# A change to a kernel

A Trainium2 kernel in Tile for eight cores. Each change is traced through the code before it is run; then its result is given, and at the end why.

## The inputs

From the reference program:

~~~python
D_MODEL = 1024
BATCH = 1
SEQ = 256
DEPTH = 2
N_META = 16
N_EVEN = (DEPTH + 1) // 2
N_ODD = DEPTH // 2
EPS = 1e-6
CONV_CH = D_MODEL // 2
CONV_WIDTH = 31
SB_HEADS = 8
SB_HEAD_DIM = 64
SB_WIDTH = SB_HEADS * SB_HEAD_DIM
Q_BLOCK = 128
EVEN_IN = 2 * CONV_CH + 3 * SB_WIDTH
EVEN_MIX = CONV_CH + SB_WIDTH
LRU_WIDTH = 1408
LRU_BLOCKS = 16
LRU_BLOCK_DIM = LRU_WIDTH // LRU_BLOCKS
LRU_CONV_WIDTH = 4
LRU_C = 8.0
D_FF = 2688
N_EXPERTS = 8
TOP_K = 2
D_FF_EXPERT = 3584
kernel_name = 'hybrid_conv_stickbreak_rglru_moe'
~~~

The reference program's inputs, by name, type and shape, before any split over the cores:

~~~text
x: bfloat16 [1, 256, 1024]
meta_tokens: bfloat16 [16, 1024]
mix_norm_even: bfloat16 [1, 1024]
w_in_even: bfloat16 [1, 1024, 2560]
conv_w: bfloat16 [1, 31, 512]
conv_b: bfloat16 [1, 512]
conv_ln_g: bfloat16 [1, 512]
conv_ln_b: bfloat16 [1, 512]
q_norm_g: bfloat16 [1, 64]
k_norm_g: bfloat16 [1, 64]
w_out_even: bfloat16 [1, 1024, 1024]
ffn_norm_even: bfloat16 [1, 1024]
ffn_w_gate: bfloat16 [1, 1024, 2688]
ffn_w_up: bfloat16 [1, 1024, 2688]
ffn_w_down: bfloat16 [1, 2688, 1024]
mix_norm_odd: bfloat16 [1, 1024]
w_in_odd: bfloat16 [1, 1024, 2816]
lru_conv_w: bfloat16 [1, 4, 1408]
lru_conv_b: bfloat16 [1, 1408]
gate_r_w: bfloat16 [1, 16, 88, 88]
gate_r_b: bfloat16 [1, 1408]
gate_i_w: bfloat16 [1, 16, 88, 88]
gate_i_b: bfloat16 [1, 1408]
lru_lambda: bfloat16 [1, 1408]
w_out_odd: bfloat16 [1, 1408, 1024]
ffn_norm_odd: bfloat16 [1, 1024]
router_w: bfloat16 [1, 1024, 8]
moe_w_gate: bfloat16 [1, 8, 1024, 3584]
moe_w_up: bfloat16 [1, 8, 1024, 3584]
moe_w_down: bfloat16 [1, 8, 3584, 1024]
~~~

## The kernel

This version passes the check below. Parts that the changes do not touch are left out, as marked.

~~~python
import numpy as np
import ml_dtypes
import concourse.bass as bass
from concourse import mybir
AF = mybir.ActivationFunctionType
ALU = mybir.AluOpType
BF = mybir.dt.bfloat16
F32 = mybir.dt.float32
I32 = mybir.dt.int32
EPS = 1e-6
GROUPS = [list(range(8))]
ALL = ("core_a", "core_b", "hbm")
LNEXP = "natural_log_exp_and_others"
T = 272
NT = 34
CAP = 256
def input_shard_spec():
    return {
        "conv_w": (None, None, ALL),
        "conv_b": (None, ALL),
        "ffn_w_gate": (None, None, ALL),
        "ffn_w_up": (None, None, ALL),
        "ffn_w_down": (None, ALL, None),
# ... lines 24 to 35 left out
def _constants():
# ... lines 37 to 45 left out
    cols["iota"] = np.broadcast_to(np.arange(CAP)[None], (128, CAP)).astype(np.float32)
    cols["valid"] = ((p < NT) & ~((p < 16) & (np.arange(8)[None] == 0))).astype(np.float32)
# ... lines 48 to 50 left out
    for k, v in cols.items():
        off[k] = (o, v.shape[1])
        o += v.shape[1]
        arrays.append(v)
    return off, np.concatenate(arrays, axis=1).astype(ml_dtypes.bfloat16), np.eye(128).astype(ml_dtypes.bfloat16)
def kernel(tc, ins, outs):
    nc = tc.nc
    sy, ac, ve, po, pe = nc.sync, nc.scalar, nc.vector, nc.gpsimd, nc.tensor
    out = outs[0]
    pid = nc.partition_id()
    SYNC = mybir.DependencyInfo(mybir.DependencyClass.Sync, mybir.DependencyReason.DATA)
    off, carr, iarr = _constants()
    ctab = nc.inline_tensor(carr, name="ctab")
    itab = nc.inline_tensor(iarr, name="itab")
    def after(late, early):
        tc.add_manual_dep(late.ins, early.ins.name, SYNC, reason="pace")
    with (
        tc.sbuf_pool(name="cst", bufs=1) as cst,
        tc.sbuf_pool(name="big", bufs=1) as big,
        tc.psum_pool(name="ps", bufs=7) as psp,
        tc.psum_pool(name="pw", bufs=1) as pswarm,
        tc.manual_schedule(),
    ):
        def bank(dt=F32):
            return psp.tile([128, 512 if dt == F32 else 1024], dt, name="bank")
        MU, MD, R0 = 57344, 2 * 57344, 3 * 57344
        LAY = {
# ... lines 78 to 86 stand in the diff
                LAY[nm] = base
                base += (size + 31) // 32 * 32
            return base
        lay(R0, ("junk", 2048), ("sq", 544), ("rq", 1088), ("qh", 1088), ("zc", 1728), ("sp", 864), ("ww", 864),
# ... lines 91 to 101 stand in the diff
                if name in LAY:
                    return big.tile(shape, dt, name=name, offset=LAY[name])
                return cst.tile(shape, dt, name=name)
        act = wts = Arena()
        ident = cst.tile([128, 128], BF, name="ident")
        C = cst.tile([128, carr.shape[1]], BF, name="C")
        xt = act.tile([128, 3, 1024], BF, name="xt")
# ... lines 109 to 114 stand in the diff
        rwf = cst.tile([128, 8, 8], F32, name="rwf")
        def cc(name, rows=128, lo=0, n=None):
            o, w = off[name]
# ... lines 118 to 136 stand in the diff
                out=win[:, :, slot * 64:(slot + 1) * 64],
# ... lines 138 to 148 stand in the diff
            po.dma_start(out=vecB[r:r + n, 0:w_], in_=ins[nm][0].rearrange("(r c) -> r c", c=w_))
        po.dma_start(out=vecB[48:56, 0:88], in_=ins["lru_conv_w"][0].rearrange("j (b c) -> (j b) c", c=88))
        T_ = {}
        mgt, mut, mdt = [None] * 7, [None] * 7, [None] * 14
        def simple(nm, shape, view, src):
            def go():
                if nm not in T_:
                    T_[nm] = wts.tile(shape, BF, name=nm)
                return view(T_[nm]), src
            return go
        def gu(fc, kh, t):
            def go():
                lst, nm, o = ((mgt, "moe_w_gate", 0), (mut, "moe_w_up", MU))[t]
                if lst[fc] is None:
                    lst[fc] = big.tile([128, 8, 512], BF, name=f"{nm}{fc}", offset=o + fc * 8192)
                src = ins[nm][0, 0, kh * 512:(kh + 1) * 512, fc * 512:(fc + 1) * 512]
                return lst[fc][:, kh * 4:(kh + 1) * 4, :], src.rearrange("(k p) f -> p k f", p=128)
            return go
        def down(fp):
            def go():
                mdt[fp] = big.tile([128, 2, 1024], BF, name=f"md{fp}", offset=MD + fp * 4096)
                src = ins["moe_w_down"][0, 0, fp * 256:(fp + 1) * 256, :]
                return mdt[fp][:], src.rearrange("(f p) n -> p f n", p=128)
            return go
        wod, wid = ins["w_out_even"], ins["w_in_odd"]
        loads = []
        for h in range(2):
            for q in range(2):
                loads.append(simple("wo", [128, 8, 1024], lambda t, h=h, q=q: t[h * 64:(h + 1) * 64, q * 4:(q + 1) * 4, :],
                                    wod[0, h * 512 + q * 256:h * 512 + (q + 1) * 256, :].rearrange("(r p) n -> p r n", p=64)))
        for nm, inm in (("fg", "ffn_w_gate"), ("fu", "ffn_w_up")):
            loads.append(simple(nm, [128, 8, 336], lambda t: t[:], ins[inm][0].rearrange("(k p) f -> p k f", p=128)))
        loads.append(simple("fd", [112, 3, 1024], lambda t: t[:], ins["ffn_w_down"][0].rearrange("(k p) n -> p k n", p=112)))
        for h, base in ((1, 1408), (0, 0)):
            loads.append(simple("wio", [128, 8, 352], lambda t, h=h: t[:, :, h * 176:(h + 1) * 176],
                                wid[0, :, bass.ds(pid * 176 + base, 176)].rearrange("(k p) c -> p k c", p=128)))
        n_early = len(loads)
        loads.append(simple("woo", [88, 2, 1024], lambda t: t[:], ins["w_out_odd"][0].rearrange("(k p) n -> p k n", p=88)))
        loads.append(simple("gr", [88, 2, 88], lambda t: t[:], ins["gate_r_w"][0].rearrange("b i j -> i b j")))
        loads.append(simple("gi", [88, 2, 88], lambda t: t[:], ins["gate_i_w"][0].rearrange("b i j -> i b j")))
        loads.append(lambda: (rw[:], ins["router_w"][0].rearrange("(k p) e -> p k e", p=128)))
        loads += [gu(fc, kh, t) for fc in range(6) for kh in range(2) for t in range(2)]
        loads += [down(fp) for fp in (8, 9, 10, 11)]
        loads += [gu(6, kh, t) for kh in range(2) for t in range(2)]
        loads += [down(fp) for fp in (12, 13, 2, 3, 4, 5, 6, 7, 0, 1)]
        load_at = [0]
        def prefetch(n, dep):
            for i in range(n):
                if load_at[0] < len(loads):
                    o, src = loads[load_at[0]]()
                    load_at[0] += 1
                    d = sy.dma_start(out=o, in_=src)
                    if i == 0 and dep is not None:
                        after(d, dep)
        def exchange(dst, src, **pattern):
            shared = dict(shared_ins=[src], shared_outs=[dst]) if "reduce" in pattern else dict(shared_outs=[dst])
            with tc.collective(replica_groups=GROUPS, sems=1, **shared) as col:
                (recv,) = col.sems
                inc = col.remote_dma_broadcast_einops(dst, src, remote_sem=recv, **pattern)
                col.wait_inc(recv, inc, acquire=[dst])
# ... lines 209 to 216 stand in the diff
        c512 = cst.tile([64, 64], BF, name="c512")
        nones = cst.tile([128, 128], BF, name="nones")
# ... lines 219 to 228 stand in the diff
        junk2 = act.tile([128, 1024], BF, name="junk2")
        upad = act.tile([128, 304], BF, name="upad")
        vtok = act.tile([128, 3, 64], BF, name="vtok")
        xn = act.tile([128, 3, 1024], BF, name="xn")
        selw = act.tile([128, 528], BF, name="selw")
        sel = act.tile([128, 3, NT], BF, name="sel")
        ve.memset(ssq[:], 1.0)
        ve.memset(cd[:], 1.0 / 1024)
        ve.memset(c512[:], 1.0 / 512)
        ve.memset(nones[:], -1.0)
        ve.memset(upad[:], 0.0)
        ve.memset(vtok[:], 0.0)
        ve.memset(selw[:], 0.0)
# ... lines 242 to 256 stand in the diff
                o = i * T
                pe.transpose(b[:, o:o + 128], xn[:, 0, k * 128:(k + 1) * 128], idt())
                pe.transpose(b[:, o + 128:o + 256], xn[:, 1, k * 128:(k + 1) * 128], idt())
# ... lines 260 to 275 stand in the diff
        for k in range(8):
            pe.matmul(G2[:, 0:T], win[:, k, 128:256], xT[:, k, :], start=k == 0, stop=k == 7)
        sq = act.tile([128, T], BF, name="sq")
        ac.activation(sq[:], G1[:, 0:T], AF.Square)
        mq = bank()
        pe.matmul(mq[:, 0:T], cc("bd64"), sq[:], start=True, stop=True)
        vps = bank()
        for i, (o, n) in enumerate(((0, 128), (128, 128), (256, 16))):
            for k in range(8):
                pe.matmul(vps[0:n, i * 64:(i + 1) * 64], xT[:, k, o:o + n], win[:, k, 256:320], start=k == 0, stop=k == 7)
# ... lines 286 to 288 left out
        ve.tensor_scalar(out=sg[:], in0=G2[64:128, 0:T], scalar1=-40.0, scalar2=None, op0=ALU.max)
        ac.activation(sg[:], sg[:], AF.Exp, scale=-1.0)
        qh = act.tile([64, 2, T], BF, name="qh")
        ve.scalar_tensor_tensor(out=qh[:, 0, :], in0=G1[0:64, 0:T], scalar=gq8[:], in1=rq[0:64, :], op0=ALU.mult, op1=ALU.mult)
        ve.tensor_tensor(out=qh[:, 1, :], in0=G1[64:128, 0:T], in1=rq[64:128, :], op=ALU.mult)
        ac.activation(sg[:], sg[:], AF.Ln, bias=1.0)
        ac.activation(sg[:], sg[:], AF.Exp, scale=-1.0)
        zz = bank()
        W = 432
        pe.matmul(zz[:, 0:W], idt(), cc("mask"), start=True, stop=False, skip_group_check=True)
        pe.matmul(zz[:, 0:272], qh[:, 1, 0:128], qh[:, 0, :], start=False, stop=False, skip_group_check=True)
        pe.matmul(zz[:, 272:416], qh[:, 1, 128:256], qh[:, 0, 128:272], start=False, stop=False, skip_group_check=True)
        pe.matmul(zz[0:16, 416:432], qh[:, 1, 256:272], qh[:, 0, 256:272], start=False, stop=True, skip_group_check=True)
        zc = act.tile([128, W], F32, name="zc")
        sp = act.tile([128, W], BF, name="sp")
        ve.tensor_scalar(out=zc[:], in0=zz[:, 0:W], scalar1=40.0, scalar2=None, op0=ALU.min)
        ac.activation(zc[:], zc[:], AF.Exp)
        ac.activation(zc[:], zc[:], AF.Ln, bias=1.0)
        ve.tensor_tensor(out=upad[0:64, 30:30 + T], in0=G2[0:64, 0:T], in1=sg[:], op=ALU.mult)
        po.tensor_copy(out=upad[64:128, 29:29 + T], in_=upad[0:64, 30:30 + T])
        ve.tensor_copy(out=vtok[:, 0:2, :], in_=vps[:, 0:128].rearrange("p (s d) -> p s d", d=64))
        ve.tensor_copy(out=vtok[0:16, 2, :], in_=vps[0:16, 128:192])
        xo = bank()
        for m in range(8):
            for i, n in ((0, 128), (1, 128), (2, 16)):
# ... lines 314 to 331 stand in the diff
        pe.matmul(ops[64:128, 256:272], vtok[:, 2, :], ww[:, 416:432], start=False, stop=True, skip_group_check=True)
        vb = bank(BF)
        pe.transpose(vb[:, 0:64], vecB[:, :], idt(64, 64))
        ac.copy(mix[64:128, :], ops[64:128, 0:T])
# ... lines 336 to 341 stand in the diff
        warm(10)
        lm = bank()
        for r in range(8):
            pe.matmul(lm[0:64, 0:NT], c512[:], mixr[0:64, r, :], start=r == 0, stop=r == 7)
        warm(2)
        xc = act.tile([64, 8, NT], F32, name="xc")
        b1 = ve.tensor_tensor(out=xc[:], in0=mixr[0:64, :, :], in1=lm[0:64, 0:NT].unsqueeze(1).to_broadcast([64, 8, NT]), op=ALU.subtract)
        prefetch(3, b1)
        wo = T_["wo"]
        lsq = act.tile([64, 8, NT], BF, name="lsq")
        ac.activation(lsq[:], xc[:], AF.Square)
        lv = bank()
        for r in range(8):
            pe.matmul(lv[0:64, 0:NT], c512[:], lsq[:, r, :], start=r == 0, stop=r == 7)
        warm(6)
        ve.tensor_tensor(out=xc[:], in0=xc[:], in1=vTB[0:64, 24:32].unsqueeze(2).to_broadcast([64, 8, NT]), op=ALU.mult)
        lrs = act.tile([64, NT], F32, name="lrs")
        rsqrt_small(lrs[:], lv[0:64, 0:NT], lrs[:])
        ac.preload_act_table_set("silu_and_others")
        ve.tensor_tensor(out=xc[:], in0=xc[:], in1=lrs[:].unsqueeze(1).to_broadcast([64, 8, NT]), op=ALU.mult)
        ve.tensor_tensor(out=xc[:], in0=xc[:], in1=vTB[0:64, 32:40].unsqueeze(2).to_broadcast([64, 8, NT]), op=ALU.add)
        ac.activation(mixr[0:64, :, :], xc[:], AF.Silu)
        ac.preload_act_table_set(LNEXP)
        wps = bank()
# ... lines 366 to 369 left out
        ve.tensor_tensor(out=h1[:], in0=wps[:, 0:T].rearrange("p (m t) -> p m t", t=NT), in1=xown[:], op=ALU.add)
        def norm_stats(h, name):
            sq = act.tile([128, 8, NT], BF, name="sqn" + name)
            ac.activation(sq[:], h[:], AF.Square)
            st = bank()
            for m in range(8):
                pe.matmul(st[:, 0:NT], cd[:], sq[:, m, :], start=m == 0, stop=m == 7)
            rs = act.tile([128, NT], F32, name="rs" + name)
            rsqrt_small(rs[:], st[:, 0:NT], rs[:])
            return rs
        def norm(h, g0, name, dt=BF):
            hg = act.tile([128, 8, NT], F32, name="hg" + name)
            ve.tensor_tensor(out=hg[:], in0=h[:], in1=vTB[:, g0:g0 + 8].unsqueeze(2).to_broadcast([128, 8, NT]), op=ALU.mult)
            rs = norm_stats(h, name)
            hn = act.tile([128, 8, NT], dt, name="hn" + name)
            ve.tensor_tensor(out=hn[:], in0=hg[:], in1=rs[:].unsqueeze(1).to_broadcast([128, 8, NT]), op=ALU.mult)
            return hn
        def gather_all(hn, name):
            hall = act.tile([128, 8, 8, NT], BF, name="hall" + name)
# ... lines 389 to 405 stand in the diff
        po.memset(Pm[:], 0.0)
        fg, fu, fd = T_["fg"], T_["fu"], T_["fd"]
        hid = act.tile([112, 3, T], BF, name="hid")
        for f in range(3):
            gp, up = bank(), bank()
            for k in range(8):
                pe.matmul(gp[0:112, 0:T], fg[:, k, f * 112:(f + 1) * 112], hall1[:, :, k, :], start=k == 0, stop=k == 7)
            for k in range(8):
                pe.matmul(up[0:112, 0:T], fu[:, k, f * 112:(f + 1) * 112], hall1[:, :, k, :], start=k == 0, stop=k == 7)
            sl = act.tile([112, T], F32, name=f"sl{f}")
            b2 = ac.activation(sl[:], gp[0:112, 0:T], AF.Silu)
            if f == 0:
                prefetch(9, b2)
            ve.tensor_tensor(out=hid[:, f, :], in0=sl[:], in1=up[0:112, 0:T], op=ALU.mult)
        ac.preload_act_table_set(LNEXP)
        send1 = act.tile([128, 8, 8, NT], BF, name="send1")
        for m in range(8):
            dp = bank()
            for f in range(3):
                pe.matmul(dp[:, 0:T], fd[:, f, m * 128:(m + 1) * 128], hid[:, f, :], start=f == 0, stop=f == 2)
            srcv = dp[:, 0:T].rearrange("p (s t) -> p s t", t=NT)
            if m % 2 == 0:
                ve.tensor_copy(out=send1[:, :, m, :], in_=srcv)
            else:
                ac.copy(send1[:, :, m, :], srcv)
        warm(14)
        h2, b3 = reduce_to_owner(send1, h1, "2")
        prefetch(1, b3)
        hn2 = norm(h2, 8, "2")
        ac.preload_act_table_set("gelu_apprx_tanh_and_others")
        hall2 = gather_all(hn2, "2")
        warm(14)
        wio, woo, gr, gi = T_["wio"], T_["woo"], T_["gr"], T_["gi"]
        xpad = act.tile([88, 2, 3 + T], BF, name="xpad")
        po.memset(xpad[:], 0.0)
# ... lines 441 to 508 stand in the diff
            else:
                ac.copy(send2[:, :, m, :], srcv)
        warm(14)
        h3, b5 = reduce_to_owner(send2, h2, "3")
        prefetch(2, b5)
        hn3 = norm(h3, 16, "3", F32)
        hb3 = act.tile([128, 8, NT], BF, name="hb3")
        ac.copy(hb3[:], hn3[:])
        po.tensor_copy(out=rwf[:], in_=rw[:])
        lp = bank()
        for m in range(8):
            pe.matmul(lp[0:NT, 0:8], hn3[:, m, :], rwf[:, m, :], start=m == 0, stop=m == 7)
# ... lines 521 to 551 stand in the diff
        ve.tensor_tensor_scan(out=cin[:], data0=onz[:], data1=mk_[:], initial=0.0, op0=ALU.mult, op1=ALU.add)
        cex = act.tile([NT, 8], BF, name="cex")
        ve.tensor_tensor(out=cex[:], in0=cin[:], in1=mk_[:], op=ALU.subtract)
        pp = bank()
        pe.matmul(pp[0:NT, 0:8], cc("us", NT, 0, NT), mkb[:], start=True, stop=False)
        pe.matmul(pp[0:NT, 0:8], cc("ones34", NT, 0, NT), cex[:], start=False, stop=True)
        pt = bank()
        pe.matmul(pt[0:NT, 0:8], cc("ones34", NT, 0, NT), mkb[:], start=True, stop=True)
        pos = act.tile([NT, 8], F32, name="pos")
        ve.scalar_tensor_tensor(out=pos[:], in0=pp[0:NT, 0:8], scalar=1.0, in1=mk_[:], op0=ALU.add, op1=ALU.mult)
        ve.tensor_scalar(out=pos[:], in0=pos[:], scalar1=-1.0, scalar2=None, op0=ALU.add)
        cnt = act.tile([1, 4], F32, name="cnt")
        cni = act.tile([1, 4], I32, name="cni")
        ve.tensor_reduce(out=cnt[:, 0:1], in_=pt[0:1, 0:8], axis=mybir.AxisListType.X, op=ALU.add)
# ... lines 566 to 571 stand in the diff
        xcmp = act.tile([128, 8, CAP], BF, name="xcmp")
        po.memset(xcmp[:], 0.0)
        ytm = act.tile([128, 2, 1024], BF, name="ytm")
        def dyn(ap):
            return ap.shape_from_register(shr)
        MB = [bank() for _ in range(4)]
        for b_ in MB:
            ve.memset(b_[:, 0:CAP], 0.0)
        for m in range(8):
            gp = MB[m % 4]
            for r in range(8):
                pe.matmul(dyn(gp[:, 0:CAP]), htall[:, r, m * 128:(m + 1) * 128], dyn(Pm[:, r, :]), start=r == 0, stop=r == 7)
            if m % 2 == 0:
# ... lines 585 to 602 stand in the diff
                hidm.append(big.tile([128, 4, CAP], BF, name=f"hidm{fc}", offset=LAY["hidm0"] if fc == 0 else (fc - 1) * 8192))
            for k in range(8):
                pe.matmul(dyn(gp[:, 0:CAP]), mgt[fc][:, k, fo * 128:(fo + 1) * 128], dyn(xcmp[:, k, :]), start=k == 0, stop=k == 7)
            for k in range(8):
                pe.matmul(dyn(up[:, 0:CAP]), mut[fc][:, k, fo * 128:(fo + 1) * 128], dyn(xcmp[:, k, :]), start=k == 0, stop=k == 7)
            sl = act.tile([128, CAP], F32, name=f"sm{f % 2}")
# ... lines 609 to 615 stand in the diff
            for s in range(2):
                pe.transpose(yb[:, s * 128:(s + 1) * 128], yTs[m][:, s * 128:(s + 1) * 128], idt())
            ve.tensor_copy(out=ytm[:, :, m * 128:(m + 1) * 128], in_=yb[:, 0:256].rearrange("p (s d) -> p s d", s=2))
        def combine(m):
            op = bank()
            for s in range(2):
# ... lines 622 to 629 stand in the diff
                pe.matmul(dyn(yp[:, 0:CAP]), mdt[f // 2][:, f % 2, m * 128:(m + 1) * 128], dyn(hidm[f // 4][:, f % 4, :]), start=f == 0, stop=f == 27)
                if f == 8 and m >= 1:
                    scatter(m - 1)
                if f == 18 and m >= 1:
                    combine(m - 1)
                    if m == 4:
                        send_half(0)
            yTs[m] = act.tile([128, CAP], BF, name=f"yT{m % 2}")
# ... lines 638 to 647 stand in the diff
        otok = act.tile([NT, 1024], BF, name="otok")
        ve.tensor_copy(out=otok[:, 0:512], in_=tb[0:NT, 0:512])
        ac.copy(otok[:, 512:1024], tb[0:NT, 512:1024])
        otall = act.tile([NT, 8, 1024], BF, name="otall")
        exchange(otall[:], otok[:], repeat="R p f -> S p R f")
        sy.dma_start(out=out[0, 18:256, :].rearrange("(r j) d -> j r d", j=NT), in_=otall[:, 1:8, :])
        ac.dma_start(out=out[0, 0:18, :], in_=otall[16:34, 0, :])
~~~

## The check

Each version is built for the chip and then run in the instruction-level simulator with its race detector on. The run must end, and the outputs must be finite and agree with the reference within bounds. A version can fail by a data race, a semaphore race, a deadlock, NaN or inf, wrong values, a read of memory that it has not written, or a refusal by the build. The simulator fills memory that was never written with NaN and refuses most reads of bytes that still belong to an earlier tile. Tile gives a tile its slot at its first write; tiles of one tag take their slots in the order in which the code first writes them, while other ready work may be reordered; a deadlock over slots is found when the kernel is built. The race detector takes semaphore waits and drains, with what follows from them, as order. Queue order serves between TensorE's matmuls and transposes, except in the row-tile case below; on another engine it does not order a compute instruction's write after an earlier compute instruction's read, whatever the distance. It also counts as data races, when nothing orders them, two engines on one PSUM bank and 32-partition quadrant, reads included; two matmuls from different row tiles of one tiling mode into one bank and quadrant; and two Pool instructions in which different Q7 cores both read or both write the same 16 partitions, the cores being counted from each operand's start partition. A wait on an engine's compute instruction covers its earlier compute instructions. Most reads of SBUF or PSUM bytes last written under another tensor's name are refused, padding included.

## Change 1, to the kernel above

~~~diff
--- before.py
+++ after.py
@@ -78,9 +78,9 @@
             "wo": MD, "xt": MD + 16384, "win": MD + 22528, "xT": MD + 27648,
             "fg": MD + 32768, "fu": MD + 38144, "fd": MD + 43520, "wio": MD + 49664, "xn": MD + 49664,
             "woo": 49152, "junk2": 53248, "gg": 106496, "tr": 108672, "ti": 110848,
-            "htall": MD + 16384, "Pm": MD, "PG": MD + 4096,
-            "send3a": MU, "send3b": MU + 2176, "rs4a": MU + 4352, "rs4b": MU + 4896, "otok": MU + 5440,
-            "of": MU + 7488, "otall": MU + 8192,
+            "htall": MD + 16128, "Pm": MD, "PG": MD + 4096,
+            "send3a": MU, "send3b": MU + 2176, "rv4a": MU + 4352, "rv4b": MU + 6528, "otok": MU + 8704,
+            "of": MU + 10752, "otall": MU + 16384,
         }
         def lay(base, *items):
             for nm, size in items:
@@ -91,11 +91,13 @@
             ("upad", 608), ("mix", 544), ("vtok", 384), ("dw", 2048), ("sg", 1088), ("selw", 1056), ("sel", 204),
             ("mixr", 544), ("xown", 1088))
         lay(R0, ("xc", 1088), ("lsq", 544), ("lrs", 136))
+        for i in ("1", "2", "3"):
+            LAY["hg" + i], LAY["sqn" + i] = 55296, 56384
         for i in ("1", "2"):
             lay(R0, ("hall" + i, 4352), ("send" + i, 4352))
-        lay(R0 + 8704, ("hid", 1632), ("sl0", 1088), ("sl1", 1088), ("sl2", 1088))
-        lay(R0 + 8704, ("xpad", 1100), ("dl", 1408), ("xcv", 1088), ("aa", 2176), ("e2", 2176), ("yl", 1088))
-        lay(R0, ("htok", 2048), ("xcmp", 4096), ("GT", 1088), ("sm0", 1024), ("sm1", 1024), ("ytm", 4096), ("yT0", 512),
+        lay(R0 + 8704, ("hid", 1632), ("sl0", 1088), ("sl1", 1088), ("sl2", 1088), ("recv2", 4352))
+        lay(R0 + 8704, ("xpad", 1100), ("dl", 1408), ("xcv", 1088), ("aa", 2176), ("e2", 2176), ("yl", 1088), ("recv3", 4352))
+        lay(R0, ("htok", 2080), ("xcmp", 4096), ("GT", 1088), ("sm0", 1024), ("sm1", 1024), ("ytm", 4096), ("yT0", 512),
             ("yT1", 512), ("hidm0", 2048))
         class Arena:
             def tile(self, shape, dt, name):
@@ -109,6 +111,7 @@
         win = wts.tile([128, 8, 320], BF, name="win")
         vecA = cst.tile([32, 128], BF, name="vecA")
         vecB = cst.tile([64, 128], BF, name="vecB")
+        vTG = cst.tile([128, 8], F32, name="vTG")
         vTA = cst.tile([128, 32], F32, name="vTA")
         vTB = cst.tile([128, 64], F32, name="vTB")
         rw = cst.tile([128, 8, 8], BF, name="rw")
@@ -118,19 +121,20 @@
             return C[0:rows, o + lo:o + (w if n is None else lo + n)]
         def idt(rows=128, n=128):
             return ident[0:rows, 0:n]
-        po.memset(vecA[:], 0.0)
-        po.memset(vecB[:], 0.0)
+        vecG = cst.tile([8, 128], BF, name="vecG")
+        wrm = cst.tile([128, 512], BF, name="wrm")
+        EPSB = cst.tile([128, 1], F32, name="EPSB")
+        ve.memset(wrm[:], 0.0)
+        ve.memset(EPSB[:], EPS)
+        ve.memset(vecA[:], 0.0)
+        ve.memset(vecB[:], 0.0)
+        ac.dma_start(out=xt[:, 1, :], in_=ins["x"][0, 112:240, :])
+        sy.dma_start(out=xt[16:128, 0, :], in_=ins["x"][0, 0:112, :])
+        ac.preload_act_table_set(LNEXP)
         sy.dma_start(out=xt[0:16, 0, :], in_=ins["meta_tokens"][:, :])
-        sy.dma_start(out=xt[16:128, 0, :], in_=ins["x"][0, 0:112, :])
-        ac.dma_start(out=xt[:, 1, :], in_=ins["x"][0, 112:240, :])
         sy.dma_start(out=xt[0:16, 2, :], in_=ins["x"][0, 240:256, :])
-        ac.dma_start(out=ident[:], in_=itab[:, :])
-        po.dma_start(out=vecA[0:8, :], in_=ins["mix_norm_even"][0].rearrange("(r c) -> r c", c=128))
-        po.dma_start(out=vecA[8:23, :], in_=ins["conv_w"][0, 0:30, :].rearrange("(i j) c -> i (j c)", j=2))
-        po.dma_start(out=vecA[23:24, 0:64], in_=ins["conv_w"][0, 30:31, :])
-        po.dma_start(out=vecA[24:25, 0:64], in_=ins["conv_b"][:, :])
-        po.dma_start(out=vecA[25:26, 0:64], in_=ins["q_norm_g"][:, :])
-        po.dma_start(out=vecA[26:27, 0:64], in_=ins["k_norm_g"][:, :])
+        po.dma_start(out=ident[:], in_=itab[:, :])
+        po.dma_start(out=vecG[:], in_=ins["mix_norm_even"][0].rearrange("(r c) -> r c", c=128))
         wi = ins["w_in_even"]
         def load_win(eng, slot, base):
             eng.dma_start(
@@ -138,11 +142,16 @@
                 in_=wi[0, :, bass.ds(pid * 64 + base, 64)].rearrange("(k p) c -> p k c", p=128),
             )
         load_win(sy, 0, 1024)
-        load_win(ac, 1, 1536)
+        load_win(sy, 1, 1536)
         load_win(sy, 2, 0)
-        load_win(ac, 3, 512)
-        ac.dma_start(out=C[:], in_=ctab[:, :])
+        load_win(sy, 3, 512)
+        sy.dma_start(out=C[:], in_=ctab[:, :])
         load_win(sy, 4, 2048)
+        po.dma_start(out=vecA[0:15, :], in_=ins["conv_w"][0, 0:30, :].rearrange("(i j) c -> i (j c)", j=2))
+        po.dma_start(out=vecA[15:16, 0:64], in_=ins["conv_w"][0, 30:31, :])
+        po.dma_start(out=vecA[16:17, 0:64], in_=ins["conv_b"][:, :])
+        po.dma_start(out=vecA[17:18, 0:64], in_=ins["q_norm_g"][:, :])
+        po.dma_start(out=vecA[18:19, 0:64], in_=ins["k_norm_g"][:, :])
         for r, nm, w_, n in ((0, "ffn_norm_even", 128, 8), (8, "mix_norm_odd", 128, 8), (16, "ffn_norm_odd", 128, 8),
                              (24, "conv_ln_g", 64, 8), (32, "conv_ln_b", 64, 8), (40, "lru_conv_b", 88, 2),
                              (42, "gate_r_b", 88, 2), (44, "gate_i_b", 88, 2), (46, "lru_lambda", 88, 2)):
@@ -209,8 +218,6 @@
         def rsqrt_small(dst, src_ps, tmp):
             ac.activation(tmp, src_ps, AF.Ln, bias=EPSB[0:tmp.shape[0], :])
             ac.activation(dst, tmp, AF.Exp, scale=-0.5)
-        EPSB = cst.tile([128, 1], F32, name="EPSB")
-        wrm = cst.tile([128, 512], BF, name="wrm")
         wps_ = pswarm.tile([128, 512], F32, name="wps_")
         ones = cst.tile([128, 128], BF, name="ones")
         cd = cst.tile([128, 128], BF, name="cd")
@@ -219,10 +226,7 @@
         def warm(n):
             for _ in range(n):
                 pe.matmul(wps_[:], wrm[:, 0:128], wrm[:], start=True, stop=True, skip_group_check=True)
-        ve.memset(EPSB[:], EPS)
-        ve.memset(wrm[:], 0.0)
-        ac.preload_act_table_set(LNEXP)
-        warm(8)
+        warm(15)
         ssq = act.tile([128, 3], F32, name="ssq")
         rst = act.tile([128, 3], F32, name="rst")
         junk = act.tile([128, 1024], BF, name="junk")
@@ -242,15 +246,15 @@
         xT = act.tile([128, 8, T], BF, name="xT")
         ac.activation(junk[:], xt[:, 0, :], AF.Square, accum_out=ssq[:, 0:1])
         ve.scalar_tensor_tensor(out=junk2[:], in0=xt[:, 1, :], scalar=1.0, in1=xt[:, 1, :], op0=ALU.mult, op1=ALU.mult, accum_out=ssq[:, 1:2])
-        ac.activation(junk[0:16, :], xt[0:16, 2, :], AF.Square, accum_out=ssq[0:16, 2:3])
+        ve.scalar_tensor_tensor(out=junk2[0:16, :], in0=xt[0:16, 2, :], scalar=1.0, in1=xt[0:16, 2, :], op0=ALU.mult, op1=ALU.mult, accum_out=ssq[0:16, 2:3])
         ac.activation(rst[:], ssq[:], AF.Ln, scale=1.0 / 1024, bias=EPSB[:])
         ac.activation(rst[:], rst[:], AF.Exp, scale=-0.5)
         ve.tensor_copy(out=selw[:, 256:384], in_=ident[:])
         vb = bank(BF)
-        pe.transpose(vb[:, 0:32], vecA[:, :], idt(32, 32))
+        pe.transpose(vb[:, 0:8], vecG[:, :], idt(8, 8))
+        ve.tensor_copy(out=vTG[:], in_=vb[:, 0:8])
         for i, n in ((0, 128), (1, 128), (2, 16)):
             ve.tensor_scalar(out=xn[0:n, i, :], in0=xt[0:n, i, :], scalar1=rst[0:n, i:i + 1], scalar2=None, op0=ALU.mult)
-        ve.tensor_copy(out=vTA[:], in_=vb[:, 0:32])
         for g, ks in enumerate(((0, 1, 2), (3, 4, 5), (6, 7))):
             b = bank(BF)
             for i, k in enumerate(ks):
@@ -260,16 +264,19 @@
                 pe.transpose(b[:, o + 256:o + 272], xn[0:16, 2, k * 128:(k + 1) * 128], idt(16, 16))
             for i, k in enumerate(ks):
                 if k % 2 == 0:
-                    ac.activation(xT[:, k, :], b[:, i * T:(i + 1) * T], AF.Copy, scale=vTA[:, k:k + 1])
+                    ac.activation(xT[:, k, :], b[:, i * T:(i + 1) * T], AF.Copy, scale=vTG[:, k:k + 1])
                 else:
-                    ve.tensor_scalar(out=xT[:, k, :], in0=b[:, i * T:(i + 1) * T], scalar1=vTA[:, k:k + 1], scalar2=None, op0=ALU.mult)
+                    ve.tensor_scalar(out=xT[:, k, :], in0=b[:, i * T:(i + 1) * T], scalar1=vTG[:, k:k + 1], scalar2=None, op0=ALU.mult)
+        vb = bank(BF)
+        pe.transpose(vb[:, 0:32], vecA[:, :], idt(32, 32))
+        ve.tensor_copy(out=vTA[:], in_=vb[:, 0:32])
         dw = wts.tile([128, 16, 64], BF, name="dw")
         po.tensor_tensor(out=dw[:], in0=cc("id2").unsqueeze(1).to_broadcast([128, 16, 64]),
-                         in1=vTA[:, 8:24].unsqueeze(2).to_broadcast([128, 16, 64]), op=ALU.mult)
+                         in1=vTA[:, 0:16].unsqueeze(2).to_broadcast([128, 16, 64]), op=ALU.mult)
         for i in range(3):
             po.tensor_copy(out=sel[:, i, :], in_=selw[:, bass.ds(pid * NT + 256 - 128 * i, NT)])
         gq8 = cst.tile([64, 1], F32, name="gq8")
-        po.tensor_scalar(out=gq8[:], in0=vTA[0:64, 25:26], scalar1=vTA[0:64, 26:27], scalar2=0.125, op0=ALU.mult, op1=ALU.mult)
+        po.tensor_scalar(out=gq8[:], in0=vTA[0:64, 17:18], scalar1=vTA[0:64, 18:19], scalar2=0.125, op0=ALU.mult, op1=ALU.mult)
         G1, G2 = bank(), bank()
         for k in range(8):
             pe.matmul(G1[:, 0:T], win[:, k, 0:128], xT[:, k, :], start=k == 0, stop=k == 7)
@@ -314,18 +321,21 @@
                 pe.matmul(xo[:, m * NT:(m + 1) * NT], xt[0:n, i, m * 128:(m + 1) * 128], sel[0:n, i, :], start=i == 0, stop=i == 2)
         ve.tensor_tensor(out=sp[:], in0=zc[:], in1=zz[:, 0:W], op=ALU.max)
         cps = bank()
-        for i in range(16):
-            pe.matmul(cps[0:64, 0:T], dw[:, i, :], upad[:, 2 * i:2 * i + T], start=i == 0, stop=i == 15)
+        def conv(lo, hi):
+            for i in range(lo, hi):
+                pe.matmul(cps[0:64, 0:T], dw[:, i, :], upad[:, 2 * i:2 * i + T], start=i == 0, stop=i == 15)
+        conv(0, 6)
         pe.matmul(zz[:, 0:272], cc("nu"), sp[:, 0:272], start=False, stop=False, skip_group_check=True)
         pe.matmul(zz[:, 128:272], nones[:], sp[:, 272:416], start=False, stop=False, skip_group_check=True)
         pe.matmul(zz[:, 256:272], nones[:], sp[:, 416:432], start=False, stop=False, skip_group_check=True)
         pe.matmul(zz[:, 272:416], cc("nu"), sp[:, 272:416], start=False, stop=False, skip_group_check=True)
         pe.matmul(zz[:, 400:416], nones[:], sp[:, 416:432], start=False, stop=False, skip_group_check=True)
         pe.matmul(zz[:, 416:432], cc("nu"), sp[:, 416:432], start=False, stop=True, skip_group_check=True)
+        conv(6, 16)
         ww = act.tile([128, W], BF, name="ww")
         ac.activation(ww[:], zz[:, 0:W], AF.Exp)
         mix = act.tile([128, T], BF, name="mix")
-        ve.tensor_scalar(out=mix[0:64, :], in0=cps[0:64, 0:T], scalar1=vTA[0:64, 24:25], scalar2=None, op0=ALU.add)
+        ve.tensor_scalar(out=mix[0:64, :], in0=cps[0:64, 0:T], scalar1=vTA[0:64, 16:17], scalar2=None, op0=ALU.add)
         ops = bank()
         pe.matmul(ops[64:128, 0:T], vtok[:, 0, :], ww[:, 0:272], start=True, stop=False, skip_group_check=True)
         pe.matmul(ops[64:128, 128:272], vtok[:, 1, :], ww[:, 272:416], start=False, stop=False, skip_group_check=True)
@@ -336,6 +346,16 @@
         xown = act.tile([128, 8, NT], F32, name="xown")
         ve.tensor_copy(out=xown[:], in_=xo[:, 0:T].rearrange("p (m t) -> p m t", t=NT))
         ve.tensor_copy(out=vTB[:], in_=vb[:, 0:64])
+        lam = cst.tile([88, 8], F32, name="lam")
+        hb = cst.tile([88, 4], F32, name="hb")
+        ve.tensor_scalar(out=lam[:, 0:2], in0=vTB[0:88, 46:48], scalar1=-1.0, scalar2=None, op0=ALU.mult)
+        ve.tensor_scalar(out=lam[:, 2:4], in0=lam[:, 0:2], scalar1=40.0, scalar2=None, op0=ALU.min)
+        ac.activation(lam[:, 2:4], lam[:, 2:4], AF.Exp)
+        ac.activation(lam[:, 2:4], lam[:, 2:4], AF.Ln, bias=1.0)
+        ve.tensor_tensor(out=lam[:, 2:4], in0=lam[:, 2:4], in1=lam[:, 0:2], op=ALU.max)
+        ve.tensor_scalar(out=lam[:, 4:6], in0=lam[:, 2:4], scalar1=-4.0, scalar2=None, op0=ALU.mult)
+        ve.tensor_scalar(out=lam[:, 6:8], in0=lam[:, 2:4], scalar1=-8.0, scalar2=None, op0=ALU.mult)
+        ve.tensor_scalar(out=hb[:], in0=vTB[0:88, 42:46], scalar1=0.5, scalar2=None, op0=ALU.mult)
         mixr = act.tile([128, 8, NT], BF, name="mixr")
         prefetch(6, None)
         exchange(mixr[:], mix[:].rearrange("p (s t) -> p s t", t=NT), rearrange="R p S t -> S p R t")
@@ -389,17 +409,20 @@
             exchange(hall[:].rearrange("p r m t -> p r (m t)"), hn[:].rearrange("p m t -> p (m t)"), repeat="R p f -> S p R f")
             return hall
         def reduce_to_owner(send, h, name):
-            recv = act.tile([128, T], BF, name="rs" + name + "_")
-            exchange(recv[:], send[:].rearrange("p s m t -> p s (m t)"), reduce="R p S f -> S p f", op=ALU.add)
+            recv = act.tile([128, 8, T], BF, name="recv" + name)
+            exchange(recv[:], send[:].rearrange("p s m t -> p s (m t)"), rearrange="R p S f -> S p R f")
+            sm = bank()
+            for r in range(8):
+                pe.matmul(sm[:, 0:T], idt(), recv[:, r, :], start=r == 0, stop=r == 7)
             hn = act.tile([128, 8, NT], F32, name="h" + name)
-            ins_ = ve.tensor_tensor(out=hn[:], in0=recv[:].rearrange("p (m t) -> p m t", t=NT), in1=h[:], op=ALU.add)
+            ins_ = ve.tensor_tensor(out=hn[:], in0=sm[:, 0:T].rearrange("p (m t) -> p m t", t=NT), in1=h[:], op=ALU.add)
             return hn, ins_
         warm(4)
         hn1 = norm(h1, 0, "1")
         ac.preload_act_table_set("silu_and_others")
         hall1 = gather_all(hn1, "1")
         warm(12)
-        htall = act.tile([128, 8, 1024], BF, name="htall")
+        htall = act.tile([128, 8, 1040], BF, name="htall")
         Pm = act.tile([128, 8, CAP], BF, name="Pm")
         for r in range(8):
             po.memset(htall[:, r, :], 0.0)
@@ -441,68 +464,73 @@
         dl = wts.tile([88, 8, 88], BF, name="dl")
         for i in range(8):
             po.tensor_scalar(out=dl[:, i, :], in0=idt(88, 88), scalar1=vTB[0:88, 48 + i:49 + i], scalar2=None, op0=ALU.mult)
-        lam = cst.tile([88, 8], F32, name="lam")
-        po.tensor_scalar(out=lam[:, 0:2], in0=vTB[0:88, 46:48], scalar1=-1.0, scalar2=None, op0=ALU.mult)
-        po.tensor_scalar(out=lam[:, 2:4], in0=lam[:, 0:2], scalar1=40.0, scalar2=None, op0=ALU.min)
-        hb = cst.tile([88, 4], F32, name="hb")
-        po.tensor_scalar(out=hb[:], in0=vTB[0:88, 42:46], scalar1=0.5, scalar2=None, op0=ALU.mult)
-        for b in range(2):
+        def xproj(b):
             xp = bank()
             for k in range(8):
                 pe.matmul(xp[0:88, 0:T], wio[:, k, 176 + b * 88:264 + b * 88], hall2[:, :, k, :], start=k == 0, stop=k == 7)
             if b == 0:
                 b4 = ac.copy(xpad[:, b, 3:3 + T], xp[0:88, 0:T])
-                prefetch(8, b4)
+                prefetch(7, b4)
             else:
                 ve.tensor_copy(out=xpad[:, b, 3:3 + T], in_=xp[0:88, 0:T])
-        gps = []
-        for b in range(2):
-            g_ = bank()
-            for k in range(8):
-                pe.matmul(g_[0:88, 0:T], wio[:, k, b * 88:88 + b * 88], hall2[:, :, k, :], start=k == 0, stop=k == 7)
-            gps.append(g_)
         xcv = act.tile([88, 2, T], BF, name="xcv")
-        for b in range(2):
+        gg = act.tile([88, 2, T], F32, name="gg")
+        tr = act.tile([88, 2, T], F32, name="tr")
+        ti = act.tile([88, 2, T], F32, name="ti")
+        aa = act.tile([88, 2, T], F32, name="aa")
+        e2 = act.tile([88, 2, T], F32, name="e2")
+        def conv4(b):
             cp = bank()
             for j in range(4):
                 pe.matmul(cp[0:88, 0:T], dl[:, 2 * j + b, :], xpad[:, b, j:j + T], start=j == 0, stop=j == 3)
             ve.tensor_scalar(out=xcv[:, b, :], in0=cp[0:88, 0:T], scalar1=vTB[0:88, 40 + b:41 + b], scalar2=None, op0=ALU.add)
-        gg = act.tile([88, 2, T], F32, name="gg")
-        for b in range(2):
-            ac.activation(gg[:, b, :], gps[b][0:88, 0:T], AF.Gelu_apprx_tanh)
-        tr = act.tile([88, 2, T], F32, name="tr")
-        ti = act.tile([88, 2, T], F32, name="ti")
-        for w_, t_, o in ((gr, tr, 0), (gi, ti, 2)):
-            for b in range(2):
+        def gproj(b):
+            g_ = bank()
+            for k in range(8):
+                pe.matmul(g_[0:88, 0:T], wio[:, k, b * 88:88 + b * 88], hall2[:, :, k, :], start=k == 0, stop=k == 7)
+            return g_
+        def gates(b):
+            for w_, t_, o in ((gr, tr, 0), (gi, ti, 2)):
                 rp = bank()
                 pe.matmul(rp[0:88, 0:T], w_[:, b, :], xcv[:, b, :], start=True, stop=True)
                 ac.activation(t_[:, b, :], rp[0:88, 0:T], AF.Tanh, scale=0.5, bias=hb[:, o + b:o + b + 1])
+        xproj(0)
+        xproj(1)
+        conv4(0)
+        g0 = gproj(0)
+        gates(0)
+        ac.activation(gg[:, 0, :], g0[0:88, 0:T], AF.Gelu_apprx_tanh)
+        conv4(1)
+        g1 = gproj(1)
+        ac.activation(gg[:, 1, :], g1[0:88, 0:T], AF.Gelu_apprx_tanh)
+        gates(1)
         ac.preload_act_table_set(LNEXP)
-        ac.activation(lam[:, 2:4], lam[:, 2:4], AF.Exp)
-        ac.activation(lam[:, 2:4], lam[:, 2:4], AF.Ln, bias=1.0)
-        ve.tensor_tensor(out=lam[:, 2:4], in0=lam[:, 2:4], in1=lam[:, 0:2], op=ALU.max)
-        po.tensor_scalar(out=lam[:, 4:6], in0=lam[:, 2:4], scalar1=-4.0, scalar2=None, op0=ALU.mult)
-        po.tensor_scalar(out=lam[:, 6:8], in0=lam[:, 2:4], scalar1=-8.0, scalar2=None, op0=ALU.mult)
-        aa = act.tile([88, 2, T], F32, name="aa")
-        e2 = act.tile([88, 2, T], F32, name="e2")
         for b in range(2):
             ac.activation(e2[:, b, :], tr[:, b, :], AF.Exp, scale=lam[:, 6 + b:7 + b], bias=lam[:, 6 + b:7 + b])
-        ve.scalar_tensor_tensor(out=ti[:], in0=ti[:], scalar=1.0, in1=xcv[:], op0=ALU.add, op1=ALU.mult)
-        ve.tensor_scalar(out=e2[:], in0=e2[:], scalar1=0.99999994, scalar2=None, op0=ALU.min)
+            ve.scalar_tensor_tensor(out=ti[:, b, :], in0=ti[:, b, :], scalar=1.0, in1=xcv[:, b, :], op0=ALU.add, op1=ALU.mult)
+            ve.tensor_scalar(out=e2[:, b, :], in0=e2[:, b, :], scalar1=0.99999994, scalar2=None, op0=ALU.min)
         for b in range(2):
+            ac.activation(e2[:, b, :], e2[:, b, :], AF.Ln, scale=-1.0, bias=1.0)
+            ac.activation(e2[:, b, :], e2[:, b, :], AF.Exp, scale=0.5)
             ac.activation(aa[:, b, :], tr[:, b, :], AF.Exp, scale=lam[:, 4 + b:5 + b], bias=lam[:, 4 + b:5 + b])
-        ac.activation(e2[:], e2[:], AF.Ln, scale=-1.0, bias=1.0)
-        ac.activation(e2[:], e2[:], AF.Exp, scale=0.5)
-        ve.tensor_tensor(out=ti[:], in0=ti[:], in1=e2[:], op=ALU.mult)
         yl = act.tile([88, 2, T], BF, name="yl")
+        send2 = act.tile([128, 8, 8, NT], BF, name="send2")
+        dps = [bank() for _ in range(6)]
+        warm(10)
         for b in range(2):
+            ve.tensor_tensor(out=ti[:, b, :], in0=ti[:, b, :], in1=e2[:, b, :], op=ALU.mult)
             ve.tensor_tensor_scan(out=aa[:, b, :], data0=aa[:, b, :], data1=ti[:, b, :], initial=0.0, op0=ALU.mult, op1=ALU.add)
             ve.scalar_tensor_tensor(out=yl[:, b, :], in0=aa[:, b, :], scalar=0.5, in1=gg[:, b, :], op0=ALU.mult, op1=ALU.mult)
-        send2 = act.tile([128, 8, 8, NT], BF, name="send2")
-        for m in range(8):
-            dp = bank()
-            for b in range(2):
-                pe.matmul(dp[:, 0:T], woo[:, b, m * 128:(m + 1) * 128], yl[:, b, :], start=b == 0, stop=b == 1)
+            if b == 0:
+                for m in range(6):
+                    pe.matmul(dps[m][:, 0:T], woo[:, 0, m * 128:(m + 1) * 128], yl[:, 0, :], start=True, stop=False)
+        for m in range(8):
+            if m < 6:
+                dp = dps[m]
+            else:
+                dp = bank()
+                pe.matmul(dp[:, 0:T], woo[:, 0, m * 128:(m + 1) * 128], yl[:, 0, :], start=True, stop=False)
+            pe.matmul(dp[:, 0:T], woo[:, 1, m * 128:(m + 1) * 128], yl[:, 1, :], start=False, stop=True)
             srcv = dp[:, 0:T].rearrange("p (s t) -> p s t", t=NT)
             if m % 2 == 0:
                 ve.tensor_copy(out=send2[:, :, m, :], in_=srcv)
@@ -521,31 +549,32 @@
         tb = bank(BF)
         for m in range(8):
             pe.transpose(tb[0:NT, m * 128:(m + 1) * 128], hb3[:, m, :], idt())
-        htok = act.tile([NT, 1024], BF, name="htok")
+        htok = act.tile([NT, 1040], BF, name="htok")
+        ve.tensor_copy(out=htok[:, 1024:1040].bitcast(F32), in_=lp[0:NT, 0:8])
         ve.tensor_copy(out=htok[:, 0:512], in_=tb[0:NT, 0:512])
         ac.copy(htok[:, 512:1024], tb[0:NT, 512:1024])
         exchange(htall[0:NT, :, :], htok[:], repeat="R p f -> S p R f")
-        lg = act.tile([NT, 8], F32, name="lg")
-        ve.tensor_copy(out=lg[:], in_=lp[0:NT, 0:8])
-        mx = act.tile([NT, 8], F32, name="mx")
-        ve.max(out=mx[:], in_=lg[:])
-        nm = act.tile([NT, 4], F32, name="nm")
-        ve.tensor_scalar(out=nm[:, 0:1], in0=mx[:, 0:1], scalar1=-1.0, scalar2=None, op0=ALU.mult)
-        ex = act.tile([NT, 8], F32, name="ex")
-        ac.activation(ex[:], lg[:], AF.Exp, bias=nm[:, 0:1])
-        sel = act.tile([NT, 8], F32, name="sel")
-        ve.tensor_scalar(out=sel[:], in0=lg[:], scalar1=mx[:, 1:2], scalar2=None, op0=ALU.is_ge)
-        ve.scalar_tensor_tensor(out=ex[:], in0=ex[:], scalar=1.0, in1=sel[:], op0=ALU.mult, op1=ALU.mult, accum_out=nm[:, 1:2])
-        ve.reciprocal(nm[:, 2:3], nm[:, 1:2])
-        ve.tensor_scalar(out=ex[:], in0=ex[:], scalar1=nm[:, 2:3], scalar2=None, op0=ALU.mult)
+        lgo = act.tile([NT, 8], F32, name="lgo")
+        l2 = act.tile([NT, 8, 8], F32, name="l2")
+        m12 = act.tile([NT, 4, 8], F32, name="m12")
+        dd = act.tile([NT, 2, 8], F32, name="dd")
         ge = act.tile([128, 8], F32, name="ge")
-        exchange(ge[0:NT, :], ex[:], rearrange="R p S -> S p R")
-        ac.preload_act_table_set("silu_and_others")
-        ac.preload_act_table_set("silu_and_others")
         mk_ = act.tile([NT, 8], F32, name="mk_")
         mkb = act.tile([NT, 8], BF, name="mkb")
-        ve.scalar_tensor_tensor(out=mk_[:], in0=ge[0:NT, :], scalar=0.0, in1=cc("valid", NT), op0=ALU.is_gt, op1=ALU.mult)
+        lgv = htall[0:NT, :, 1024:1040].bitcast(F32)
+        b6 = ve.tensor_reduce(out=m12[:, 0, :], in_=lgv, axis=mybir.AxisListType.X, op=ALU.max)
+        ve.tensor_tensor(out=l2[:], in0=lgv, in1=m12[:, 0, :].unsqueeze(2).to_broadcast([NT, 8, 8]), op=ALU.is_ge)
+        ve.tensor_copy(out=lgo[:].unsqueeze(2), in_=lgv[:, :, bass.ds(pid, 1)])
+        ve.scalar_tensor_tensor(out=l2[:], in0=l2[:], scalar=-1e30, in1=lgv, op0=ALU.mult, op1=ALU.add)
+        ve.tensor_tensor(out=dd[:, 0, :], in0=lgo[:], in1=m12[:, 0, :], op=ALU.subtract)
+        ve.tensor_reduce(out=m12[:, 1, :], in_=l2[:], axis=mybir.AxisListType.X, op=ALU.max)
+        ve.tensor_tensor(out=mk_[:], in0=lgo[:], in1=m12[:, 1, :], op=ALU.is_ge)
+        ve.tensor_tensor(out=mk_[:], in0=mk_[:], in1=cc("valid", NT), op=ALU.mult)
         ve.tensor_copy(out=mkb[:], in_=mk_[:])
+        ve.tensor_tensor(out=dd[:, 1, :], in0=m12[:, 1, :], in1=m12[:, 0, :], op=ALU.subtract)
+        prefetch(100, b6)
+        ac.activation(dd[:], dd[:], AF.Exp)
+        ac.preload_act_table_set("silu_and_others")
         cin = act.tile([NT, 8], F32, name="cin")
         onz = act.tile([NT, 8], F32, name="onz")
         po.memset(onz[:], 1.0)
@@ -566,6 +595,9 @@
         ve.tensor_scalar(out=cni[:, 0:1], in0=cnt[:, 0:1], scalar1=2.0, scalar2=None, op0=ALU.max)
         for r in range(8):
             ve.tensor_scalar(out=Pm[0:NT, r, :], in0=cc("iota", NT), scalar1=pos[:, r:r + 1], scalar2=None, op0=ALU.is_equal)
+        ve.tensor_scalar(out=dd[:, 1, :], in0=dd[:, 1, :], scalar1=1.0, scalar2=None, op0=ALU.add)
+        ve.reciprocal(dd[:, 1, :], dd[:, 1, :])
+        ve.tensor_tensor(out=ge[0:NT, :], in0=dd[:, 0, :], in1=dd[:, 1, :], op=ALU.mult)
         nreg = pe.value_load(cni[0:1, 0:1], min_val=2, max_val=CAP)
         shr = pe.shape_register(0)
         pe.move_shape([shr], [[(1, nreg)]])
@@ -585,18 +617,19 @@
                 ve.tensor_copy(out=xcmp[:, m, :], in_=gp[:, 0:CAP])
             else:
                 ac.copy(xcmp[:, m, :], gp[:, 0:CAP])
-        PG = act.tile([NT, 8, CAP], BF, name="PG")
-        for r in range(8):
-            ve.tensor_scalar(out=PG[:, r, :], in0=Pm[0:NT, r, :], scalar1=ge[0:NT, r:r + 1], scalar2=None, op0=ALU.mult)
-        GT = act.tile([128, 2, 8, NT], BF, name="GT")
-        for s in range(2):
-            gb = bank(BF)
-            for r in range(8):
-                pe.transpose(gb[:, r * NT:(r + 1) * NT], PG[:, r, s * 128:(s + 1) * 128], idt(NT, NT))
-            ac.copy(GT[:, s, :, :], gb[:, 0:T].rearrange("p (r t) -> p r t", t=NT))
-        prefetch(100, None)
         hidm = []
+        GT = None
         for f in range(28):
+            if f == 6:
+                PG = act.tile([NT, 8, CAP], BF, name="PG")
+                for r in range(8):
+                    ve.tensor_scalar(out=PG[:, r, :], in0=Pm[0:NT, r, :], scalar1=ge[0:NT, r:r + 1], scalar2=None, op0=ALU.mult)
+                GT = act.tile([128, 2, 8, NT], BF, name="GT")
+                for s in range(2):
+                    gb = bank(BF)
+                    for r in range(8):
+                        pe.transpose(gb[:, r * NT:(r + 1) * NT], PG[:, r, s * 128:(s + 1) * 128], idt(NT, NT))
+                    ac.copy(GT[:, s, :, :], gb[:, 0:T].rearrange("p (r t) -> p r t", t=NT))
             gp, up = MB[f % 2 * 2], MB[f % 2 * 2 + 1]
             fc, fo = divmod(f, 4)
             if fo == 0:
@@ -609,7 +642,7 @@
             ac.activation(sl[:], gp[:, 0:CAP], AF.Silu)
             ve.tensor_tensor(out=hidm[fc][:, fo, :], in0=sl[:], in1=up[:, 0:CAP], op=ALU.mult)
         send3 = [act.tile([128, 8, 4, NT], BF, name="send3" + x) for x in "ab"]
-        rs4 = [act.tile([128, 4, NT], BF, name="rs4" + x) for x in "ab"]
+        rv4 = [act.tile([128, 8, 4 * NT], BF, name="rv4" + x) for x in "ab"]
         yTs = [None] * 8
         def scatter(m):
             yb = bank(BF)
@@ -622,8 +655,12 @@
                 pe.matmul(op[:, 0:T], ytm[:, s, m * 128:(m + 1) * 128], GT[:, s, :, :], start=s == 0, stop=s == 1)
             ac.copy(send3[m // 4][:, :, m % 4, :], op[:, 0:T].rearrange("p (s t) -> p s t", t=NT))
         def send_half(h):
-            exchange(rs4[h][:].rearrange("p m t -> p (m t)"), send3[h][:].rearrange("p s m t -> p s (m t)"),
-                     reduce="R p S f -> S p f", op=ALU.add)
+            exchange(rv4[h][:], send3[h][:].rearrange("p s m t -> p s (m t)"), rearrange="R p S f -> S p R f")
+        sm = bank()
+        def sum_half(h):
+            n = 4 * NT
+            for r in range(8):
+                pe.matmul(sm[:, h * n:(h + 1) * n], idt(), rv4[h][:, r, :], start=r == 0, stop=r == 7, skip_group_check=True)
         for m in range(8):
             yp = MB[m % 4]
             for f in range(28):
@@ -638,10 +675,12 @@
             ac.copy(yTs[m][:], yp[:, 0:CAP])
         scatter(7)
         combine(7)
+        sum_half(0)
         send_half(1)
+        sum_half(1)
         of = act.tile([128, 8, NT], BF, name="of")
         for h in range(2):
-            ve.tensor_tensor(out=of[:, h * 4:(h + 1) * 4, :], in0=rs4[h][:], in1=h3[:, h * 4:(h + 1) * 4, :], op=ALU.add)
+            ve.tensor_tensor(out=of[:, h * 4:(h + 1) * 4, :], in0=sm[:, h * 4 * NT:(h + 1) * 4 * NT].rearrange("p (m t) -> p m t", t=NT), in1=h3[:, h * 4:(h + 1) * 4, :], op=ALU.add)
         tb = bank(BF)
         for m in range(8):
             pe.transpose(tb[0:NT, m * 128:(m + 1) * 128], of[:, m, :], idt())
~~~

### Trace

1. Hunks in order.
 - LAY: `htall` to MD+16128, `rv4a/rv4b` replace `rs4a/rs4b`, `otok`, `of`, `otall` moved.
 - lay(): `hg*`/`sqn*` at 55296/56384, new `recv2`, `recv3`, `htok` 2080 bytes.
 - Head: `vecG`/`vTG`, earlier memsets, DMAs on other queues, `vecA` rows renumbered; `warm(15)`.
 - Norm: third square sum on VectorE; the `vecA` transpose later.
 - Attention: conv split 6+10. `lam`, `hb` computed early on VectorE/ScalarE.
 - `reduce_to_owner`: gather into `recv`, sum by identity matmuls in a bank.
 - LRU: reordered per block; six `dps` banks.
 - Router: logits travel inside `htok`/`htall`; top-2 computed by the receiver; `prefetch(100, b6)` moved up.
 - MoE: `PG`/`GT` built at f == 6; final halves gathered and summed in `sm`.

2. Byte layout. `htall` is 8·1040·2 = 16640 bytes, MD+16128 to MD+32768, ending exactly where `fg` starts. Its first 256 bytes lie in `wo` (MD to MD+16384), which the left-out `wps` matmuls presumably read; the `h1` add that uses `wps` precedes the memset in code. `hg` 8·34·4 = 1088 gives 55296..56384, and `sqn` 544 ends at 56928, below MU = 57344. `junk2` ends at 55296 and `woo` at 53248. `rv4a` is 8·136·2 = 2176, to MU+6528; `rv4b` to MU+8704; `otok` 2048 to MU+10752; `of` 544 to MU+11296; `otall` MU+16384..32768. No two overlap, and they lie on `mut` tiles, consumed by then.

3. Space. `recv2` starts at 8704+1632+3·1088 = R0+13600. `recv3` starts at R0+8704+9056 (with `xpad` rounded to 1120) = R0+17760 and ends at R0+22112, about 4.3 KiB of growth. Against it, three `hg`+`sqn` pairs (4896 bytes) and two 544-byte receive tiles leave `cst`; additions there are several hundred bytes. The net is downwards.

4. Head. `pe.transpose(vb[:, 0:8], vecG[:, :], idt(8, 8))` reads eight fully loaded rows. In `vecA`, conv rows are 0..14 plus row 15, whose upper 64 columns are the memset zeros; bias is 16, gains 17 and 18. Uses match: `vTA[:, 0:16]`, `vTA[0:64, 16:17]`, 17:18, 18:19. Rows 19..31 are memset zeros, so the 32-row transpose reads written bytes. `EPSB` and `wrm` are set before use.

5. `lam` early: does anything feed it late? `vTB` is copied the line before. Columns 0:2, 2:4, 4:6, 6:8 are all written before their readers, and Exp and Ln are in the `LNEXP` set. The formula is the removed one.

6. `reduce_to_owner`. src is [p, S, 272], dst [p, R, 272], the same pattern shape as the passing `mixr` exchange. `pe.matmul(sm[:, 0:T], idt(), recv[:, r, :], start=r == 0, stop=r == 7)` is one group in one bank, fp32, 272 columns. VectorE then takes one PSUM input. Legal, and the sum is more precise than a bf16 reduce.

7. LRU banks, seven slots. Earlier users (`xp`, `cp`, `g_`, `rp`) are all evacuated by ScalarE/VectorE work that does not need `dps`. `dps[0..5]` take six; m = 6 takes a seventh; m = 7 needs the slot of `dps[0]`, whose second matmul and evacuation come before it on TensorE and VectorE. Each bank holds one open group: start at b = 0, stop at b = 1. No slot cycle. `warm(10)` uses its own pool.

8. Could `e2` or `ti` be used half-written? Per b the chain is Exp, min, Ln, Exp, then `ti[:, b, :]` times `e2[:, b, :]`; both blocks are written before reading, and Tile emits the waits.

9. Router. `htok[:, 1024:1040].bitcast(F32)` is 16 bf16 = 8 fp32 at byte 2048, aligned. All 1040 columns are written before the exchange. `lgv` has row pitch 2080 bytes, divisible by 4. For one source r: m1 = max; `l2` = (lg ≥ m1)·(−1e30)+lg; m2 = its max; `mk_` = own ≥ m2, times `valid`. Weight is exp(own−m1)/(1+exp(m2−m1)), the softmax renormalised over two. Tokens not chosen have `pos` = −1, so `Pm` is zero for them and their unmasked `ge` (finite) is multiplied by 0. `lgv[:, :, bass.ds(pid, 1)]` stays in 0..7. The matmuls read only columns below 1024 of `htall`, zero on partitions 34..127 from the memset.

10. The moved prefetch. Loads number 9+4+24+4+4+10 = 55. Calls before it take 6+3+9+1+7+2 = 28. The remaining 27 are the rest of gu up to fc 5, down 8..11, gu 6, down 12, 13, 2, 3, 4, 5, 6, 7, 0, 1. In code these now precede the `htall` reads for `xcmp`, the `is_equal` writes of `Pm`, and `PG`. Down 3 covers MD+12288..16384, hitting `htall` by 256 bytes; 4..7 cover the rest; 0 covers `Pm`; 1 covers `PG`. Does a load overwrite live `htall`? Tile's release of a tile depends on all its accessors, so the first write of `md3` waits for the last `xcmp` matmul.

11. Does that wait close a cycle? The SP queue stops at down 3, after every gu load and down 8..13 and 2. The `xcmp` matmuls need `htall`, `Pm`, and the count register, none from SP. They finish; 3..7 go. Down 0 waits for the release of `Pm`, whose last readers are the `PG` multiplies at f == 6. Those need `PG`'s slot at MD+4096, where `wo` is gone and down 1 is not yet written because it sits behind down 0 on the same queue. The slot is given at first write, so `PG` takes it first; down 1 then waits for `PG`'s transposes.

12. Correction of the comfort in step 11: it rests on slots being given as engines progress. If first writes were fixed strictly in code order across engines, `md1` would precede `PG`, `PG` would wait for the down matmuls, and those sit behind `PG`'s transposes on TensorE: a cycle. The first-write rule orders only tiles of one tag, and `md1` and `PG` have different names. The order 2, 3, …, 7, 0, 1 fits the dynamic reading exactly.

13. Up to f = 5 TensorE needs only gu 0 and 1, already loaded, so f == 6 is reached. At f == 6 four `MB` banks and two `gb` fit in seven. `GT` is bound before `combine` is first called.

14. Tail. `sm` is first written in `sum_half(0)` after `combine(7)`. `start` for h = 1 clears the bank's bits, not data (the Trainium skill's PSUM page), and group 0 is finished with no later adds; columns 0..135 and 136..271 are disjoint. VectorE reads after both groups. `rv4[h]` is [128, 8, 136], matching its pattern.

15. Weighing. Arithmetic, shapes, banks and initialisation close. The riskiest access is the early `md3..md7`, `md0`, `md1` loads over `htall`, `Pm` and `PG`; it is closed by release after all accessors together with down 0 queued ahead of down 1. A remaining exposure is a slot deadlock at build. The forecast is a pass.

Verdict before the run: it passes the check (chance of passing: 69 in 100).

### Result

The version deadlocked.

~~~text
concourse.bass_interp.DeadlockException: Deadlock detected!
Tile md0_1072 (needed by I-1073, InstDMACopy from kernel.py::209) is waiting for a slot of tag 'offset=114688 bytes=4096 bufs=1 align_bytes=32' of pool 'big' (bufs=1); all of that tag's slots are held by Pm_577.
If the tiles on a line above must be live at the same time, raise bufs= for their tag or give some of them another tag.
If tiles on the same bytes must be live at the same time, give one of them other bytes, for example with offset= or a larger ring window.
Core 0, ins I-1075, InstDMACopy from kernel.py::209 deadlocked waiting for instruction I-1073, InstDMACopy from kernel.py::209 to start in instruction I-1075
Core 0, ins I-1319, InstTensorScalarPtr from kernel.py::626 deadlocked waiting for instruction I-1075, InstDMACopy from kernel.py::209 to start in instruction I-1319
Core 0, ins I-1320, InstTensorScalarPtr from kernel.py::626 deadlocked waiting for instruction I-1319, InstTensorScalarPtr from kernel.py::626 to start in instruction I-1320
Core 0, ins I-1320, InstTensorScalarPtr from kernel.py::626 deadlocked waiting for instruction I-1075, InstDMACopy from kernel.py::209 to start in instruction I-1320
Core 0, ins I-1321, InstTensorScalarPtr from kernel.py::626 deadlocked waiting for instruction I-1320, InstTensorScalarPtr from kernel.py::626 to start in instruction I-1321
Core 0, ins I-1323, InstTensorScalarPtr from kernels/tile_own_0
~~~

## Why change 1 failed

Another version passed the same check. Against the failing version:

~~~diff
--- before.py
+++ after.py
@@ -7,6 +7,7 @@
 BF = mybir.dt.bfloat16
 F32 = mybir.dt.float32
 I32 = mybir.dt.int32
+U16 = mybir.dt.uint16
 EPS = 1e-6
 GROUPS = [list(range(8))]
 ALL = ("core_a", "core_b", "hbm")
@@ -553,7 +554,7 @@
         ve.tensor_copy(out=htok[:, 1024:1040].bitcast(F32), in_=lp[0:NT, 0:8])
         ve.tensor_copy(out=htok[:, 0:512], in_=tb[0:NT, 0:512])
         ac.copy(htok[:, 512:1024], tb[0:NT, 512:1024])
-        exchange(htall[0:NT, :, :], htok[:], repeat="R p f -> S p R f")
+        exchange(htall[0:NT, :, :].bitcast(U16), htok[:].bitcast(U16), repeat="R p f -> S p R f")
         lgo = act.tile([NT, 8], F32, name="lgo")
         l2 = act.tile([NT, 8, 8], F32, name="l2")
         m12 = act.tile([NT, 4, 8], F32, name="m12")
@@ -572,7 +573,7 @@
         ve.tensor_tensor(out=mk_[:], in0=mk_[:], in1=cc("valid", NT), op=ALU.mult)
         ve.tensor_copy(out=mkb[:], in_=mk_[:])
         ve.tensor_tensor(out=dd[:, 1, :], in0=m12[:, 1, :], in1=m12[:, 0, :], op=ALU.subtract)
-        prefetch(100, b6)
+        prefetch(len(loads) - load_at[0] - 7, b6)
         ac.activation(dd[:], dd[:], AF.Exp)
         ac.preload_act_table_set("silu_and_others")
         cin = act.tile([NT, 8], F32, name="cin")
@@ -617,6 +618,7 @@
                 ve.tensor_copy(out=xcmp[:, m, :], in_=gp[:, 0:CAP])
             else:
                 ac.copy(xcmp[:, m, :], gp[:, 0:CAP])
+        prefetch(5, None)
         hidm = []
         GT = None
         for f in range(28):
@@ -630,6 +632,7 @@
                     for r in range(8):
                         pe.transpose(gb[:, r * NT:(r + 1) * NT], PG[:, r, s * 128:(s + 1) * 128], idt(NT, NT))
                     ac.copy(GT[:, s, :, :], gb[:, 0:T].rearrange("p (r t) -> p r t", t=NT))
+                prefetch(100, None)
             gp, up = MB[f % 2 * 2], MB[f % 2 * 2 + 1]
             fc, fo = divmod(f, 4)
             if fo == 0:
~~~

`prefetch(100, b6)` issues all 27 remaining loads on the sync queue ahead of the expert code. The order ends `..., 6, 7, 0, 1`. `md0` sits at `MD`, 114688, the bytes of `Pm`; `md1` at MD+4096, the bytes of `PG`.

The message gives the cycle. I-1073, the load of `md0`, waits for the slot that `Pm_577` holds. I-1075, from the same `sy.dma_start` line 209 and the only load listed after `md0`, is the load of `md1`; it waits behind I-1073. I-1319, a VectorE `InstTensorScalarPtr` from line 626, which counted from the hunk header `+617,19` is the `PG[:, r, :]` multiply, waits for I-1075 to start. Yet `Pm` is released only after those multiplies, its last readers. So `md0` needs `PG` done, `PG` needs `md1` started, and `md1` needs `md0`.

The link from `PG` to `md1` follows from the code and message: tiles placed by offset that overlap are first written in code order, each waiting for the last use of the tiles written earlier on its bytes, and these two, at one offset with one size, also share one tag, of the form `offset=... bytes=... bufs=1`. `md1` is written in code before `PG`.

The repair holds back seven loads, issues 3 to 7 in `prefetch(5, None)` after `xcmp`, and 0 and 1 in `prefetch(100, None)` after `PG` and `GT`. Code order then agrees with the dependences: a cure. The U16 bitcasts do not bear on this.

On a chip. The build stops while the instructions are being ordered, so no program exists and nothing reaches a chip.

The trace in hindsight. Step 12 went wrong. It named the failing cycle's link from `PG` to `md1`, then dismissed it: "The first-write rule orders only tiles of one tag, and `md1` and `PG` have different names." It assumed that a tag is a name. `big.tile(shape, dt, name=name, offset=LAY[name])` places tiles by offset; `PG` at MD+4096 and `md1` at MD+4096 are both 4096 bytes per partition, and the message's tag is offset plus bytes. The stated first-write rule therefore put `md1` first. Step 11's claim that `PG` "takes it first" was wrong for the same reason. Step 15 repeated the error: "down 0 queued ahead of down 1" does not close the risk, it is one of the links of the cycle. The cycle closes even earlier than step 12 drew it, on `md0` waiting for `Pm`, with no TensorE work needed. The removed `prefetch(100, None)`, which stood after `PG` and `GT`, showed what had kept the order safe.

Step 3 set three pairs of `hg`/`sqn` against `cst`; `sqn2` and the rest do fit 4896 bytes, so its sum stands. Step 10's counts, 55, 28 and 27, also stand.

To carry over. When a prefetch is moved earlier, compare the bytes of each load's tile with those of tiles first written later in the code: code order of first writes binds tiles placed by offset that overlap, and under `tc.manual_schedule()` a load queued behind one that waits on the later tile's input closes a cycle.
